# A change to a kernel

A Trainium2 kernel in raw Bass. Each change is traced through the code before it is run; then its result is given, and at the end why.

## The inputs

From the reference program:

~~~python
D_MODEL = 1024
BATCH = 1
SEQ = 1024
DEPTH = 1
ML_H = 4
ML_HD = D_MODEL // 8
ML_W = ML_H * ML_HD
ML_CONV = 4
ML_CHUNK = 64
ATT_H = 8
ATT_KV = 2
ATT_HD = 64
ATT_W = ATT_H * ATT_HD
WINDOW = 128
ATT_BLOCK = WINDOW
ROPE_THETA = 10000.0
MIX_W = ML_W + ATT_W
IN_COLS = 4 * ML_W + 2 * ML_H + ATT_W + 2 * ATT_KV * ATT_HD
D_FF = 2816
FFN_CONV = 3
N_MOD = 6
RMS_EPS = 1e-6
HEAD_DIM = 64
N_Q_HEADS = 8
N_KV_HEADS = 2
Q_PER_KV = N_Q_HEADS // N_KV_HEADS
ATTN_WIDTH = N_Q_HEADS * HEAD_DIM
KV_WIDTH = N_KV_HEADS * HEAD_DIM
ROPE_PAIRS = HEAD_DIM // 4
Q_BLOCK = 128
POOL_WINDOWS = (2, 4, 8, 16)
N_POOL_GROUPS = len(POOL_WINDOWS)
POOL_WIDTH = D_MODEL - ATTN_WIDTH
POOL_GROUP_DIM = POOL_WIDTH // N_POOL_GROUPS
MIX_WIDTH = ATTN_WIDTH + POOL_WIDTH
IN_WIDTH = ATTN_WIDTH + 2 * KV_WIDTH + POOL_WIDTH
D_FF_2 = ((8 * D_MODEL // 3 + 255) // 256) * 256
GRID_W = 64
EPS = 1e-6
_drawn_inputs = setup_inputs
def setup_inputs(seed=0):
    out = dict(first_inputs(seed))
    for name, value in second_inputs(seed + 1).items():
        if name != "x":
            out[name + "_2"] = value
    return out
def setup_inputs(seed=0):
    import zlib
    import numpy as np
    out = dict(_drawn_inputs(seed))
    spreads = {}
    factors = {'pre_mix_g': 3.751,
     'ml_conv_b': 8.0,
     'ml_i_b': 200.0,
     'ml_norm_g': 7.46,
     'attn_sinks': 8.0,
     'attn_norm_g': 4.042,
     'post_mix_g': 3.787,
     'pre_ffn_g': 2.773,
     'ffn_conv_b': 6.994,
     'post_ffn_g': 3.962,
     'norm1_g_2': 2.774,
     'q_norm_g_2': 8.0,
     'k_norm_g_2': 8.0,
     'pool_b_2': 6.442,
     'pool_scale_2': 3.127,
     'norm2_g_2': 7.709}
    for name, (base, spread) in spreads.items():
        noise = np.random.default_rng([zlib.crc32(name.encode()), seed]).standard_normal(out[name].shape)
        drawn = base * np.exp(spread * noise) if base else spread * noise
        out[name] = __import__('jax').numpy.asarray(drawn.astype(out[name].dtype))
    for name, factor in factors.items():
        out[name] = (out[name] * factor).astype(out[name].dtype)
    return out
~~~

## The kernel

This version passes the check below. Parts that the changes do not touch are left out, as marked.

~~~python
import math
from contextlib import ExitStack
import concourse.bass as bass
from concourse import mybir
F32 = mybir.dt.float32
F32R = mybir.dt.float32r
ALU = mybir.AluOpType
ACT = mybir.ActivationFunctionType
AX = mybir.AxisListType
P = 128
D = 1024
T = 1024
DK = D // P
NB = T // P
HALF = 512
FF = 2816
FT = FF // P
# ... lines 18 to 23 left out
RING = 4
RAW = 2
# ... lines 26 to 34 left out
T_FF2 = T_OUT2 + DK
# ... lines 36 to 48 left out
class At:
    def __init__(self, off, i=None, per=0):
        self.off, self.i, self.per = off, i, per
    def __add__(self, k):
        return At(self.off + k, self.i, self.per)
    def val(self, mul=1, add=0):
        return self.off * mul + add if self.i is None else self.i * (self.per * mul) + (self.off * mul + add)
    def half(self, mul=1, add=0):
        return At(self.off // 2, self.i, self.per // 2).val(mul, add)
# ... lines 58 to 67 left out
class Chain:
    def __init__(self, eng, sem, start):
        self.eng, self.sem, self.n, self.box = eng, sem, start[0], start
# ... lines 71 to 74 left out
    def wait(self, back=0):
# ... lines 76 to 80 left out
def block_kernel(nc, a, out):
    ctx = ExitStack()
    with ctx:
# ... lines 84 to 86 left out
        def sem(name):
            if name not in sems:
                sems[name] = cleared.pop() if cleared else ctx.enter_context(nc.semaphore(name))
            return sems[name]
# ... lines 91 to 97 left out
        identF = sb("identF", [P, P])
# ... lines 99 to 109 left out
        with nc.sbuf_tensor("row_hi", [P, RING * D], F32) as row_hi:
            pass
        whi = sb("whi", [P, RING, D], F32R)
        with nc.sbuf_tensor("row_lo", [P, RING * D], F32) as row_lo:
            pass
        wlo = sb("wlo", [P, RING, D], F32R)
        with nc.sbuf_tensor("chunk_work", [P, DK * T], F32) as chunk_work:
            pass
        hhi = sb("hhi", [P, DK, T], F32R)
        with nc.sbuf_tensor("lead_work", [P, DK * T], F32) as lead_work:
# ... lines 120 to 125 left out
        with nc.sbuf_tensor("arena_lead", [P, (FREE_KB - 32 - ATT_KB) * 256], F32), \
             nc.sbuf_tensor("query_operand", [P, ATT_KB * 256], F32R) as att_r, \
             nc.sbuf_tensor("hid_hi", [P, 4, T], F32R) as hidhi, \
             nc.sbuf_tensor("hid_lo", [P, 4, T], F32R) as hidlo:
            pass
        arena = sb("arena", [P, FREE_KB * 256])
        def ar(kb, *shape):
            n = 1
            for s in shape:
                n *= s
            v = arena[:, kb * 256:kb * 256 + n]
            if len(shape) == 2:
                return v.rearrange("p (a b) -> p a b", b=shape[1])
            return v
        ps = [ctx.enter_context(nc.psum_tensor(f"ps{i}", [P, T], F32)) for i in range(4)]
        up, down = ps[0:2], ps[2:4]
# ... lines 142 to 146 left out
        hi_done, lo_done = sem("weights_hi"), sem("weights_lo")
        used = sem("tiles_multiplied")
        up_free = sem("up_free")
# ... lines 150 to 218 left out
        def product(pe, acc, w):
            s = w.off % RING
            pe.wait_ge(lo_done, w.val(add=1 + RAW))
            for hf in range(2):
                tok = slice(hf * HALF, (hf + 1) * HALF)
                for k in range(DK):
                    ws = slice(k * P, (k + 1) * P)
# ... lines 226 to 230 left out
        def half(h):
            return slice(h * HALF, (h + 1) * HALF)
        def product_by_tiles(pe, acc, w, between, passed=None):
            s = w.off % RING
            pe.wait_ge(lo_done, w.val(add=1 + RAW))
            for k in range(DK):
                if k in between:
                    between[k]()
                ws = slice(k * P, (k + 1) * P)
# ... lines 240 to 248 left out
        def product_half(acc, w, h, ks=range(DK)):
            s, tok = w % RING, half(h)
            for k in ks:
                ws = slice(k * P, (k + 1) * P)
# ... lines 253 to 268 left out
        def pair_products(pe, w, op_lo, u0, after_two=None):
# ... lines 270 to 272 left out
            for k in range(DK):
# ... lines 274 to 276 left out
                for t in range(2):
                    s = (w + t) % RING
                    ws = slice(k * P, (k + 1) * P)
# ... lines 280 to 287 left out
        xt = ar(0, DK, T)
# ... lines 289 to 325 left out
        class Norm:
            def __init__(self, name, src, gain, shift, y=None, y_gain=None, x_in=None, x_back=None, given=None, park=True):
                self.name, self.src, self.gain, self.shift = name, src, gain, shift
                self.y, self.y_gain, self.x_in, self.x_back = y, y_gain, x_in, x_back
                self.given, self.park = given, park
                self.sq_done, self.sum_done = sem(name + "_squares"), sem(name + "_sums")
                self.x_sum, self.log_done, self.rstd_done = sem(name + "_added"), sem(name + "_logs"), sem(name + "_rstd")
                self.parked, self.scaled = sem(name + "_x_parked"), sem(name + "_scaled")
                self.op_hi, self.op_lo = sem(name + "_hi"), sem(name + "_lo")
                self.rounds = 2 if y is not None else 1
                self.sums = [given] if y is None else [given, up[0][:, :]]
                self.rstd = [cbuf[:, 2, :], cbuf[:, 3, :]]
            def sp(self, sp):
                if self.park:
                    if self.y is not None:
                        sp.wait_ge(self.x_sum, DK)
                    sp.dma_start(x_park, self.src).then_inc(self.parked, 16)
# ... lines 343 to 366 left out
            def pe(self, pe):
                if self.rounds == 2:
                    for k in range(DK):
                        pe.wait_ge(self.sq_done, k + 1)
                        sum_squares(self.sums[1], cbuf[:, k % 2, :], k == 0, k == DK - 1).then_inc(self.sum_done, 1)
# ... lines 372 to 410 left out
        with nc.Block("setup") as block:
            @block.gpsimd
            def _(pool):
# ... lines 414 to 436 left out
            def _(sp):
# ... lines 438 to 464 left out
            def _(pe):
# ... lines 466 to 502 left out
            def _(act):
# ... lines 504 to 533 left out
            def _(dve):
# ... lines 535 to 562 left out
        class HalfNorm:
            def __init__(self, name, src, gain, shift, full, y=None, y_gain=None, x_in=None, x_back=None,
                         scaled_y=None):
                self.scaled_y = scaled_y
                self.src, self.gain, self.shift, self.full = src, gain, shift, full
                self.y, self.y_gain, self.x_in, self.x_back = y, y_gain, x_in, x_back
                self.rounds = 2 if y is not None else 1
                self.squared = [sem(f"{name}_squares{r}") for r in range(self.rounds)]
                self.added = [sem(f"{name}_squares_added{r}") for r in range(self.rounds)]
                self.summed = [sem(f"{name}_sums{r}") for r in range(self.rounds)]
                self.rstd_done = [sem(f"{name}_rstd{r}") for r in range(self.rounds)]
                self.log_done, self.logs = sem(name + "_logs"), 0
                self.scaled, self.op_hi, self.op_lo = (sem(name + x) for x in ("_scaled", "_hi", "_lo"))
                if self.rounds == 2:
                    self.y_scaled, self.x_sum, self.parked = (sem(name + x) for x in ("_y_scaled", "_added", "_x_parked"))
# ... lines 578 to 681 left out
            def pe_quad(self, pe, w, early=None):
# ... lines 683 to 687 left out
                for h in range(2):
                    tok = half(h)
                    for k in range(DK):
# ... lines 691 to 695 left out
                        for t in range(2):
                            s, o = (w + t) % RING, quad[t][:, tok]
                            ws = slice(k * P, (k + 1) * P)
# ... lines 699 to 816 left out
        def in_act(act):
# ... lines 818 to 822 left out
            for t in range(N_IN):
# ... lines 824 to 855 left out
                else:
                    act.wait_ge(conv, 8)
                    nc.scalar.activation(c, acc, ACT.Sigmoid).then_inc(up_free, 1)
# ... lines 859 to 874 left out
        def in_dve(dve):
# ... lines 876 to 922 left out
            for t in range(N_IN):
# ... lines 924 to 933 left out
                if kind_of(t) == "conv":
                    acc, c = up[t % 2], cbuf[:, t % 4, :]
                    dve.wait_ge(tap, t - 5)
                    for d in (1, 2, 3):
                        if d > 1:
                            dve.wait_ge(conv_step, 2 * (t - 6) + d - 1)
                        nc.vector.scalar_tensor_tensor(out=c[:, d:T], in0=acc[:, 0:T - d], scalar=conv_w(t - 6, 3 - d),
                                                       in1=c[:, d:T], op0=ALU.mult, op1=ALU.add)\
                          .then_inc(up_free if d == 3 else conv_step, 1)
# ... lines 943 to 963 left out
        def in_pool(pool):
# ... lines 965 to 983 left out
            for t in range(18, N_IN):
                pool.wait_ge(up_free, t + 3)
# ... lines 986 to 1011 left out
        c_turned, c_tokens, c_arg, c_exp, c_weights, c_values, c_gain = (
            sem("chunk_" + x) for x in ("turned", "tokens", "exponents", "exps", "weights", "values", "gains"))
        c_main, c_update, c_out = (sem("chunk_" + x) for x in ("outputs", "update", "out_turned"))
# ... lines 1015 to 1063 left out
        def chunk_act(act, keys):
            def tokens(c):
# ... lines 1066 to 1070 left out
                nc.scalar.activation(value_tok[c % 2][:, :, 0:P], ps_v, ACT.Copy).then_inc(c_tokens, 1)
# ... lines 1072 to 1104 left out
        def chunk_pe(pe, keys):
# ... lines 1106 to 1147 left out
            pe.wait_ge(up_free, N_IN)
            turn(0)
            turn(1)
            pe.wait_ge(up_free, N_IN + 2)
# ... lines 1152 to 1163 left out
        def chunk_dve(dve, keys):
# ... lines 1165 to 1184 left out
            def numerators(c):
# ... lines 1186 to 1189 left out
                for i in range(2):
                    nc.vector.tensor_copy(n[:, 2 * i:2 * i + 2, :],
                                          up[i].rearrange("p (a b) -> p a b", b=HALF)[:, :, 0:VA]).then_inc(c_den, 1)
# ... lines 1193 to 1250 left out
        def attention(name, full, stage, ka, va):
# ... lines 1252 to 1280 left out
            S = {x: sem(f"{name}_{x}") for x in names}
            sink_neg, sink_pos = down[1][:, HALF:HALF + 8], down[1][:, HALF + 8:HALF + 16]
            class Keys:
                def act_key(self, act, g, r):
                    nc.scalar.activation(khh[64 * r:64 * r + 64, g, pad:kn], ka[64 * g:64 * g + 64, :],
                                         ACT.Copy).then_inc(S["keys"], 1)
# ... lines 1287 to 1289 left out
                def turned(self):
                    return down[0][:, :].rearrange("p (c g d) -> p c g d", g=2, d=64)
                def act_values(self, act):
                    act.wait_ge(S["vturned"], 1)
                    nc.scalar.activation(vall[:, pad // P:, :, 64:128], self.turned(), ACT.Copy).then_inc(S["vhi"], 1)
# ... lines 1295 to 1314 left out
                def pe(self, pe):
                    for c in range(NB):
                        mm = nc.tensor.transpose(down[0][:, c * P:(c + 1) * P], va[:, c * P:(c + 1) * P], identF[:, :])
                    mm.then_inc(S["vturned"], 1)
            lead = stage(Keys())
# ... lines 1320 to 1365 left out
            q_in = [[sem(f"{name}_queries{j}_{b}") for b in range(2)] for j in range(parts)]
            first_block = At(0)
            with nc.Block(name) as block:
                @block.sync
                def _(sp):
                    def fetch(n):
                        q = qsts[n.off % 2].rearrange("p j s t -> p (j s t)").bitcast(F32)
                        w = 1024 // parts
                        src = q_parts[:, bass.ds(n.val(), 1), :, :, :].rearrange("p n j s t -> p (n j s t)")
                        ge(sp, S["scores"], unit(n, 0), -per_n)
                        if n.off == 1:
                            sp.wait_ge(S["scores"], 1)
                        for j in range(parts):
                            if full and n.off == 0 and n.i is None:
                                lead.sp_query(sp, j)
                            sp.dma_start(q[:, j * w:(j + 1) * w], src[:, j * w:(j + 1) * w]).then_inc(q_in[j][n.off % 2], 16)
                    def body(n, more):
                        if more:
                            fetch(n + 1)
                    lead.sp(sp)
                    query_blocks(sp, lambda: fetch(At(0)), body)
                @block.scalar
                def _(act):
# ... lines 1389 to 1406 left out
                    def body(n, more):
                        for e in range(per_n):
# ... lines 1409 to 1415 left out
                            for h in range(2):
                                act.wait_ge(S["turned"], u.val(2, h + 1))
                                nc.scalar.activation(half_of(pths[(e // units) % 2], e, h), half_src(h),
                                                     ACT.Copy).then_inc(S["p_hi"], 1)
# ... lines 1420 to 1435 left out
                    def copy_out(gr):
                        act.wait_ge(S["pv"], gr.val(add=1))
                        ge(act, S["out"], gr)
                        nc.scalar.activation(otmp[0:64, :], ps_o[side(gr)][64:128, :], ACT.Copy).then_inc(S["out_copy"], 1)
                    query_blocks(act, ahead, body)
                @block.gpsimd
                def _(pool):
# ... lines 1443 to 1467 left out
                def _(pe):
                    def scores(n, e, first=False):
                        n, e = norm(n, e)
                        u = unit(n, e)
                        if full and e % 2 == 0 or e == 0:
                            pe.wait_ge(q_in[e // 2][n.off % 2], n.half(16, 16))
# ... lines 1474 to 1497 left out
                    def turn(n, e):
                        u, sl = unit(n, e), e % 2
                        pe.wait_ge(S["scaled"], u.val(add=1))
                        for h in range(2):
# ... lines 1502 to 1507 left out
                            mm.then_inc(S["turned"], 1)
                    def values(gr, g, last, keys=range(nkc)):
# ... lines 1510 to 1512 left out
                        if not full:
                            pe.wait_ge(S["band"], gr.half(1, 1))
# ... lines 1515 to 1561 left out
                def _(dve):
# ... lines 1563 to 1579 left out
                    def reciprocals(n, e):
# ... lines 1581 to 1584 left out
                        if not full:
                            nc.vector.tensor_tensor(su, su, sk, ALU.add).then_inc(S["sum"], 1)
                            dve.wait_ge(S["sum"], u.val(add=1))
# ... lines 1588 to 1633 left out
        class FirstLead:
            def __init__(self, keys):
                self.keys = keys
            def sp(self, sp):
                in_sp(sp)
                chunk_sp(sp)
            def act(self, act):
                in_act(act)
                chunk_act(act, self.keys)
                self.keys.act_values(act)
                act.wait_ge(c_done, NB)
                for i in range(2):
                    act.wait_ge(spilled[i], 64)
# ... lines 1647 to 1650 left out
            def pe(self, pe):
                in_pe(pe)
                self.last_turn = chunk_pe(pe, self.keys)
                pe.wait_ge(c_num, NB)
            def pe_second(self, pe):
                self.last_turn()
            def dve(self, dve):
                in_dve(dve)
                chunk_dve(dve, self.keys)
                dve.wait_ge(c_done, NB)
# ... lines 1661 to 1663 left out
        class Mix:
            def __init__(self):
                self.squared, self.summed, self.log_done, self.rstd_done = (
                    sem("mix_" + x) for x in ("squares", "sums", "logs", "rstd"))
                self.product = sem("mix_products")
                self.op_hi, self.op_lo = sem("mix_hi"), sem("mix_lo")
            def tile(self, j):
                return hml[:, j, :] if j < 4 else qa[:, j - 4, :]
            def act(self, act):
                def hi(j):
                    nc.scalar.activation(hhi[:, j, :], self.tile(j), ACT.Copy).then_inc(self.op_hi, 1)
# ... lines 1675 to 1697 left out
            def dve(self, dve):
                def lo(j):
                    dve.wait_ge(self.op_hi, j + 1)
                    nc.vector.tensor_tensor(hlo[:, j, :], self.tile(j), hhi[:, j, :].bitcast(F32), ALU.subtract)\
                      .then_inc(self.op_lo, 1)
                for j in range(4):
                    lo(j)
                for t in range(2):
                    split_lo(dve, At(T_OUT + t + AHEAD))
                dve.wait_ge(self.rstd_done, 1)
                for i in range(5):
                    if i < 4:
                        nc.vector.scalar_tensor_tensor(out=qa[:, i, :], in0=qa[:, i, :], scalar=par_col("attn_norm_g", i),
                                                       in1=cbuf[:, 0, :], op0=ALU.mult, op1=ALU.mult).then_inc(self.product, 1)
                    if i >= 1:
                        lo(3 + i)
        y1 = ar(32, DK, T)
        x_back1 = sem("x_back1")
        class OutProjection:
            def __init__(self, name, base, lead, norm, back):
                self.base, self.lead, self.norm, self.back = base, lead, norm, back
                self.u0 = n_up[0]
                n_up[0] += DK
                self.first_half = sem(name + "_first_halves")
            def sp(self, sp):
                sp.wait_ge(self.lead.op_lo, DK)
                sp.dma_start(xt, x_park).then_inc(self.back, 16)
                for t in range(4, DK + 4):
                    load(sp, At(self.base + t), tile_source(At(self.base + t)))
            def pe(self, pe):
                norm, base = self.norm, self.base
                self.lead.pe_pair(pe, base, self.u0)
                for t in (2, 3):
                    pe.wait_ge(up_free, self.u0 + t + 1)
                    product(pe, up[t % 2], At(base + t))
                for i in range(4):
                    if i < 2:
                        pe.wait_ge(up_free, self.u0 + 4 + i + 1)
                    pe.wait_ge(lo_done, base + 4 + i + 1 + RAW)
# ... lines 1737 to 1746 left out
        class OutFirst(OutProjection):
# ... lines 1748 to 1751 left out
            def act(self, act):
                norm, base = self.norm, self.base
                self.lead.act(act)
                for t in range(4):
# ... lines 1756 to 1758 left out
                    self.take(act, t, 0, up[t % 2]).then_inc(up_free, 1)
# ... lines 1760 to 1764 left out
                def second(i):
                    multiplied(act, At(base + 4 + i))
                    self.take(act, 4 + i, 1, quad[i]).then_inc(up_free, 1)
# ... lines 1768 to 1790 left out
            def dve(self, dve):
                norm, base = self.norm, self.base
                self.lead.dve(dve)
                for t in range(2, 6):
                    split_lo(dve, At(base + t + AHEAD))
                def split(i):
                    split_lo(dve, At(base + DK + i))
                norm.dve_y(dve, 0, range(0, 4))
                split(0)
                norm.dve_y(dve, 0, range(4, 8))
                split(1)
                norm.dve_y(dve, 0, range(8, DK + 1))
                split(2)
                norm.dve_operands(dve, 0, range(0, 5))
                split(3)
                norm.dve_operands(dve, 0, range(5, DK + 1))
                norm.dve_y(dve, 1, range(DK + 1))
                norm.dve_operands(dve, 1, range(DK + 1))
# ... lines 1809 to 1811 left out
                norm.add_squares(pool, 1, 0, range(1, 4))
                norm.add_squares(pool, 0, 1, range(4, 5))
                norm.add_squares(pool, 1, 0, range(4, 7))
                norm.add_squares(pool, 0, 1, range(5, 7))
                norm.add_squares(pool, 1, 1, range(1, 7))
        norm_ffn = HalfNorm("norm_ffn", xt, lambda k: coef_col(2, k), lambda k: mod[:, 24 + k:25 + k], 4, y=y1,
                            y_gain=lambda k: coef_col(1, k), x_in=xt, x_back=x_back1,
                            scaled_y=[[down[i][:, half(h)] for i in range(2)] for h in range(2)])
        w_out = OutFirst("w_out", T_OUT, Mix(), norm_ffn, x_back1)
# ... lines 1821 to 1833 stand in the diff
                with loop.Fori(0, trips) as i:
                    for k in range(2):
                        middle(At(1 + k, i, 2))
                if tail:
                    middle(At(groups - 2))
                last()
            def tail_rows():
                return [tile_no(At(groups - 1), 4), tile_no(At(groups - 1), 5)] + last_tiles()
            def tail_bank(n):
                return down[n // 2 % 2][:, half(n % 2)]
            def tail_add(dve, n):
                fo, tok = n % DK, half(n // DK)
                dve.wait_ge(B["sum"], n + 1)
                nc.vector.tensor_tensor(y[:, fo, tok], y[:, fo, tok], tail_bank(n), ALU.add).then_inc(B["added"], 1)
# ... lines 1848 to 1853 left out
            def evacuated(eng, g, k):
                if g.off == 0 and k >= 2:
                    eng.wait_ge(F["late"], k - 1)
                else:
                    eng.wait_ge(up_free, up_no(g, k).val(add=u0 + 3 - (2 if g.off else 0)))
            def evac_sem(g, k):
                return F["late"] if g.off == 0 and k >= 2 else up_free
# ... lines 1861 to 1866 left out
            def last_tiles():
                return [At(base + N_FF - 2 + k) for k in range(2)]
            def sp_program(sp):
# ... lines 1870 to 1874 left out
                def last():
                    if tail:
                        middle(At(groups - 1))
                    ahead = (4, 2) if tail else (6, 0)
                    for k in range(ahead[0]):
                        w = base + N_FF - 2 + k
                        if w < N_TILES:
                            fetch(At(w))
                    if tail:
                        sp.wait_ge(used, tail_rows()[0].off + RING)
                        sp.dma_start(x_back, x_park).then_inc(tail.x_back, 16)
# ... lines 1886 to 1891 stand in the diff
                        norm.park(sp)
                each_group(first, sp, middle, last)
            def pe_program(pe):
                def ups(g):
                    for k in range(4):
                        pe.wait_ge(up_free, up_no(g, k).val(add=u0 - 1))
                        product(pe, up[k % 2], tile_no(g, k))
                def first():
                    lead.pe(pe)
                    norm.pe_quad(pe, base)
                def last():
                    if tail:
# ... lines 1904 to 1910 stand in the diff
                        fo, tok = n % DK, half(n // DK)
                        s, p, o = rows[r].off % RING, (2 + r) % 4, tail_bank(n)
                        ws = slice(fo * P, (fo + 1) * P)
                        nc.tensor.matmul(o, whi[:, s, ws], hidhi[:, p, tok], start=(r == 0), stop=False)
                        nc.tensor.matmul(o, whi[:, s, ws], hidlo[:, p, tok], start=False, stop=False)
                        mm = nc.tensor.matmul(o, wlo[:, s, ws], hidhi[:, p, tok], start=False, stop=(r == 3))
                        if ending:
                            mm.then_inc(B["sum"], 1)
                        return mm
                    def bank_free(n):
                        if n < 4:
                            pe.wait_ge(F["dfree"], 8 * (groups - 2) + 1 + n // 2)
                        else:
                            pe.wait_ge(B["added"], n - 3)
                    for since in (0, 4):
                        for n in range(since, since + 4):
                            bank_free(n)
                            if n == 0:
                                for w in rows[0:2]:
                                    pe.wait_ge(lo_done, w.off + 1 + RAW)
                                pe.wait_ge(F["plo"], FT - 2)
                            part(n, 0, False)
                            part(n, 1, False)
                        for n in range(since, since + 4):
                            if n == 0:
                                for w in rows[2:4]:
                                    pe.wait_ge(lo_done, w.off + 1 + RAW)
                                pe.wait_ge(F["plo"], FT)
# ... lines 1939 to 1953 left out
                def downs(g, rows):
                    pe.wait_ge(F["plo"], pair_no(g, 1).val(add=1))
                    for w in rows:
                        pe.wait_ge(lo_done, w.val(add=1 + RAW))
                    for fo in range(DK):
                        d = At(8 * g.off + fo, g.i, 16 if g.i is not None else 0)
                        pe.wait_ge(F["dfree"], d.val(add=1))
                        for hf in range(2):
                            tok = slice(hf * HALF, (hf + 1) * HALF)
                            for r, w in enumerate(rows):
                                s, p = w.off % RING, 2 * (g.off % 2) + r
                                ws = slice(fo * P, (fo + 1) * P)
                                o = down[fo % 2][:, tok]
                                nc.tensor.matmul(o, whi[:, s, ws], hidhi[:, p, tok], start=(r == 0), stop=False)
                                nc.tensor.matmul(o, whi[:, s, ws], hidlo[:, p, tok], start=False, stop=False)
                                mm = nc.tensor.matmul(o, wlo[:, s, ws], hidhi[:, p, tok], start=False, stop=(r == 1))
                        if fo == DK - 1:
                            mm.then_inc(used, 2)
                        else:
                            mm.then_inc(F["dsum"], 1)
                def middle(g):
                    ups(g)
                    downs(g + (-1), [tile_no(g, 4), tile_no(g, 5)])
                each_group(first, pe, middle, last)
            def act_program(act):
                def tile(g, k):
# ... lines 1980 to 1983 left out
                    acc, c = (up[k % 2] if g.off else quad[k])[:, :], cb(p, k % 2)
                    if conv_gelu:
                        ge0 = p.off >= 2
                        if ge0:
                            act.wait_ge(F["plo"], p.val(add=-1))
                        nm = FT * (k % 2)
                        nc.scalar.activation(c, acc, ACT.Identity, scale=ff_par("ffn_conv_w2", p, nm),
                                             bias=ff_par("ffn_conv_b", p, nm)).then_inc(F["tap"], 1)
                        if k % 2 == 0:
                            evacuated(act, g, k)
                            nc.scalar.activation(c, c, ACT.Gelu_apprx_tanh).then_inc(F["act"], 1)
                    elif k % 2 == 0:
                        if p.off >= 2:
                            act.wait_ge(F["plo"], p.val(add=-1))
                        nc.scalar.activation(c, acc, ACT.Silu).then_inc(evac_sem(g, k), 1)
                def pair_hi(g, k):
                    p = pair_no(g, k // 2)
                    act.wait_ge(F["prod"], p.val(add=1))
                    nc.scalar.activation(hidhi[:, p.off % 4, :], cb(p, 1), ACT.Copy).then_inc(F["phi"], 1)
                def first():
                    lead.act(act)
# ... lines 2005 to 2008 left out
                def middle(g):
                    for k in range(4):
                        tile(g, k)
                        if k == 1:
                            pair_hi(g, k)
                    for k in range(4, 6):
                        split_hi(act, tile_no(g, k) + AHEAD)
                    pair_hi(g, 3)
                def last():
# ... lines 2018 to 2023 stand in the diff
                    def squares(h, k):
                        act.wait_ge(B["added"], h * DK + k + 1)
                        tail.square(act, 0, k, h, y[:, k, :])
                    def split(i, part):
                        split_hi_half(act, At(next_w + i), part, B["sum"], DK + 4, B["early_hi"])
                    for k in range(DK):
                        squares(0, k)
                    tail.act_rstd(act, 0, 0)
                    tail.x_squares(act, 0, range(0, 1))
# ... lines 2033 to 2054 left out
                    split_hi(act, At(next_w + 2))
                    tail.x_squares(act, 1, range(0, 2))
                    split_hi(act, At(next_w + 3))
# ... lines 2058 to 2061 left out
            def dve_program(dve):
                def tile(g, k):
# ... lines 2064 to 2066 left out
                    acc, c = up[k % 2] if g.off else quad[k], cb(p, k % 2)
                    if conv_gelu:
                        nm = FT * (k % 2)
                        dve.wait_ge(F["tap"], t.val(add=1))
                        nc.vector.scalar_tensor_tensor(out=c[:, 1:T], in0=acc[:, 0:T - 1],
                                                       scalar=ff_par("ffn_conv_w01", p, 2 * FT + nm), in1=c[:, 1:T],
                                                       op0=ALU.mult, op1=ALU.add).then_inc(F["step"], 1)
                        dve.wait_ge(F["step"], t.val(add=1))
# ... lines 2075 to 2077 left out
                    elif k % 2 == 1:
                        multiplied(dve, w)
                        evacuated(dve, g, k - 1)
                        if p.off >= 2:
                            dve.wait_ge(F["plo"], p.val(add=-1))
                        nc.vector.tensor_tensor(c, acc[:, :], cb(p, 0), ALU.mult).then_inc(evac_sem(g, k), 1)
                        evacuated(dve, g, k)
                        dve.sem_inc(F["prod"], 1)
                def pair_product(g, k):
                    if conv_gelu:
                        p = pair_no(g, k // 2)
                        dve.wait_ge(F["act"], p.val(add=1))
                        evacuated(dve, g, k)
                        nc.vector.tensor_tensor(cb(p, 1), cb(p, 1), cb(p, 0), ALU.mult).then_inc(F["prod"], 1)
                def pair_lo(g, k):
                    p = pair_no(g, k // 2)
                    dve.wait_ge(F["phi"], p.val(add=1))
                    nc.vector.tensor_tensor(hidlo[:, p.off % 4, :], cb(p, 1), hidhi[:, p.off % 4, :].bitcast(F32),
                                            ALU.subtract).then_inc(F["plo"], 1)
                def add_down(g, rows, fos=range(DK)):
                    for fo in fos:
                        if fo == DK - 1:
                            dve.wait_ge(used, rows[1].val(add=1 + RING))
                        else:
                            dve.wait_ge(F["dsum"], At(7 * g.off + fo, g.i, 14 if g.i is not None else 0).val(add=1))
                        nc.vector.tensor_tensor(y[:, fo, :], y[:, fo, :], down[fo % 2][:, :], ALU.add)\
                          .then_inc(F["dfree"], 1)
                def first():
                    lead.dve(dve)
# ... lines 2107 to 2111 left out
                    dve.wait_ge(F["late"], 2)
                    dve.sem_inc(F["dfree"], 2)
                    if conv_gelu:
                        dve.wait_ge(F["zero"], 1)
                def middle(g):
                    rows = [tile_no(g, 4), tile_no(g, 5)]
# ... lines 2118 to 2122 left out
                    add_down(g + (-1), rows, range(0, 2))
                    pair_product(g, 3)
                    split_lo(dve, rows[0] + AHEAD)
                    add_down(g + (-1), rows, range(2, 3))
                    split_lo(dve, rows[1] + AHEAD)
                    add_down(g + (-1), rows, range(3, 4))
                    pair_lo(g, 3)
                    add_down(g + (-1), rows, range(4, DK))
                def last():
# ... lines 2132 to 2138 stand in the diff
                        tile(g, k)
                        if k == 1:
                            pair_product(g, k)
                            pair_lo(g, k)
                    pair_product(g, 3)
                    pair_lo(g, 3)
                    split_lo(dve, rows[2])
                    split_lo(dve, rows[3])
                    def add(n):
                        if n == 2 * DK - 1:
                            dve.wait_ge(used, next_w + RING)
                            nc.vector.tensor_tensor(y[:, DK - 1, half(1)], y[:, DK - 1, half(1)], tail_bank(n), ALU.add)\
                              .then_inc(B["added"], 1)
                        else:
                            tail_add(dve, n)
                    def split(i, part):
                        split_lo_half(dve, At(next_w + i), part, B["early_hi"], i + 1, B["early_lo"])
# ... lines 2156 to 2179 left out
                    split_lo(dve, At(next_w + 2))
                    tail.dve_y(dve, 1, range(2, 5))
                    split_lo(dve, At(next_w + 3))
# ... lines 2183 to 2185 left out
            def pool_program(pool):
                lead.pool(pool)
                if conv_gelu:
                    pool.wait_ge(norm.scaled, 2 * DK)
                    pool.wait_ge(norm.parked, 32)
                    nc.gpsimd.memset(y[:, :, :], 0.0).then_inc(F["zero"], 1)
# ... lines 2192 to 2220 left out
        class Pooling:
            def __init__(self):
                self.loaded, self.given, self.step, self.mean = (
                    sem("pool_" + x) for x in ("in", "given", "steps", "means"))
                self.product_done, self.biased, self.steps = sem("pool_out"), sem("pool_bias"), 0
            def sp(self, sp):
                sp.dma_start(edge_t, a["edge"]).then_inc(self.loaded, 16)
                sp.dma_start(pool_wt, a["pool_w_2"][0].rearrange("g c d -> c g d")).then_inc(self.loaded, 16)
# ... lines 2229 to 2270 left out
            def pe(self, pe):
                for g in (2, 3):
                    pe.wait_ge(self.biased, g - 1)
                    self.product(g)
            def act(self, act, g):
                act.wait_ge(self.product_done, g + 1)
                nc.scalar.activation(pool_u[:, g, :], down[g % 2][:, :], ACT.Identity, bias=coef[:, 32 + g:33 + g],
                                     scale=par_col("pool_scale_2", g)).then_inc(self.biased, 1)
# ... lines 2279 to 2282 left out
        tables, squared, summed, logs, roots, normed, turned, stepped, q_hi, q_lo, passed = (
# ... lines 2284 to 2288 left out
        class SecondInput:
            def __init__(self, keys):
                self.keys = keys
# ... lines 2292 to 2295 left out
            def sp(self, sp):
                ffn1.sp(sp)
                sp.wait_ge(used, T_IN2 + RING)
                pooling.sp(sp)
                sp.dma_start(cos_t, a["rope"][:, 2, :]).then_inc(tables, 16)
                sp.dma_start(sin_t, a["rope"][:, 3, :]).then_inc(tables, 16)
                for t in range(4, N_IN2 + 4):
                    load(sp, At(t + T_IN2), tile_source(At(t + T_IN2)))
                    if t >= 11:
                        self.store(sp, t - 11)
# ... lines 2306 to 2321 left out
            def rotate(self, pe, n):
# ... lines 2323 to 2328 left out
                mm.then_inc(turned, 1)
            def pe(self, pe):
                ffn1.pe(pe)
                norm1_2.pe_quad(pe, T_IN2, ffn1.early)
                for t in range(4, N_IN2):
                    pe.wait_ge(up_free, in2_base + t + 1)
# ... lines 2335 to 2347 left out
                pe.wait_ge(up_free, in2_base + 8 + 3)
            def pe_second(self, pe):
                pe.wait_ge(up_free, in2_base + 9 + 3)
# ... lines 2351 to 2358 left out
            def query_hi(self, act, j):
# ... lines 2360 to 2363 left out
                nc.scalar.activation(self.hi_part(j).bitcast(F32R), self.row_of(5 + j), ACT.Copy).then_inc(q_hi, 1)
            def act(self, act):
                ffn1.act(act)
                act.wait_ge(norm1_2.parked, 32)
                for t in range(N_IN2):
# ... lines 2369 to 2383 left out
                    if t in POOLED2:
                        g = (t - 1) % 8 % 4
                        nc.scalar.activation(padded[g][:, 8:8 + T], acc, ACT.Copy)
                        nc.scalar.activation(pool_u[:, g, :], acc, ACT.Copy).then_inc(up_free, 1)
                        act.wait_ge(up_free, in2_base + t + 3)
                        act.sem_inc(pooling.given, 1)
                    else:
                        nc.scalar.activation(self.row_of(t), acc, ACT.Copy).then_inc(up_free, 1)
                    if t in ROPED2:
                        n = ROPED2.index(t)
                        act.wait_ge(up_free, in2_base + t + 3)
# ... lines 2395 to 2410 left out
            def rope(self, dve, n):
# ... lines 2412 to 2414 left out
                dve.wait_ge(turned, n + 1)
# ... lines 2416 to 2423 left out
            def dve(self, dve):
                ffn1.dve(dve)
                for t in range(N_IN2):
                    if t >= 2:
                        split_lo(dve, At(t + T_IN2 + AHEAD))
                    if t == 5:
                        self.head_norm(dve, 0)
                    if t == 6:
                        self.rope(dve, 0)
                    if t >= 7:
                        self.query_lo(dve, t - 7)
                    if t >= 6:
                        self.head_norm(dve, t - 5)
                    if 6 <= t < 9:
                        self.rope(dve, t - 5)
                dve.wait_ge(passed, 4)
                self.keys.dve_keys(dve, 0)
                self.keys.dve_keys(dve, 1)
                self.rope(dve, 4)
# ... lines 2443 to 2468 left out
        class Operands:
            def __init__(self):
                self.op_hi, self.op_lo = sem("mix2_hi"), sem("mix2_lo")
# ... lines 2472 to 2476 left out
            def act(self, act):
                def hi(j):
                    if j >= 4:
                        act.wait_ge(pooling.biased, j - 3)
                    nc.scalar.activation(hhi[:, j, :], self.tile(j), ACT.Copy).then_inc(self.op_hi, 1)
                hi(0)
                hi(1)
                pooling.act(act, 0)
                pooling.act(act, 1)
                for j in range(2, 6):
                    hi(j)
                pooling.act(act, 2)
                pooling.act(act, 3)
                hi(6)
                hi(7)
                for t in range(2):
                    split_hi(act, At(T_OUT2 + t + AHEAD))
            def dve(self, dve):
                for j in range(DK):
                    dve.wait_ge(self.op_hi, j + 1)
                    nc.vector.tensor_tensor(hlo[:, j, :], self.tile(j), hhi[:, j, :].bitcast(F32), ALU.subtract)\
                      .then_inc(self.op_lo, 1)
                for t in range(2):
                    split_lo(dve, At(T_OUT2 + t + AHEAD))
        class OutSecond(OutProjection):
            def act(self, act):
# ... lines 2503 to 2505 left out
                def squares(t, h):
                    if t < 4:
                        act.wait_ge(up_free, self.u0 + t + 3)
                    elif h == 0:
                        act.wait_ge(self.first_added, t - 3)
                    else:
                        act.wait_ge(up_free, self.u0 + t + 3)
# ... lines 2513 to 2537 left out
            def dve(self, dve):
                norm, base = self.norm, self.base
                self.lead.dve(dve)
                def add(t, h):
                    tok = slice(0, T) if t < 4 else half(h)
                    acc = up[t % 2] if t < 4 else quad[t - 4]
# ... lines 2544 to 2547 left out
                    return nc.vector.tensor_tensor(xt[:, t, tok], xt[:, t, tok], acc[:, tok], ALU.add)
                def split(i):
                    split_lo(dve, At(base + DK + i))
                for t in range(4):
# ... lines 2552 to 2555 left out
                    add(t, 0).then_inc(up_free, 1)
# ... lines 2557 to 2561 left out
                add(4, 1).then_inc(up_free, 1)
                split(0)
                norm.dve_operands(dve, 0, range(3, 6))
                add(5, 1).then_inc(up_free, 1)
                split(1)
                norm.dve_operands(dve, 0, range(6, DK + 1))
                add(6, 1).then_inc(up_free, 1)
                split(2)
                add(7, 1).then_inc(up_free, 1)
                split(3)
                norm.dve_operands(dve, 1, range(DK + 1))
            def pool(self, pool):
                self.norm.add_squares(pool, 0, 0, range(1, 7))
                self.norm.add_squares(pool, 0, 1, range(4, 7))
        x_again = sem("x_again")
# ... lines 2577 to 2583 stand in the diff
                ffn2.sp(sp)
            @block.tensor
            def _(pe):
                ffn2.pe(pe)
            @block.scalar
            def _(act):
                ffn2.act(act)
            @block.vector
            def _(dve):
                ffn2.dve(dve)
# ... lines 2594 to 2622 stand in the diff
        "pool_scale_2", "w_out_2", "norm2_g_2", "w_gate_2", "w_up_2", "w_down_2"]
def position_tables():
    import numpy as _np
    f = _np.float32
    t = _np.arange(T)
    inv = _np.power(f(10000.0), -_np.arange(32, dtype=f) / f(32)).astype(f)
    ang1 = (t.astype(f)[None, :] * inv[:, None]).astype(f)
    one = _np.tile(ang1, (4, 1))
    inv = _np.power(f(10000.0), -_np.arange(16, dtype=f) / f(16)).astype(f)
# ... lines 2632 to 2636 left out
    for g, w in enumerate((2, 4, 8, 16)):
# ... lines 2638 to 2640 left out
def kernel(**inputs):
# ... lines 2642 to 2651 left out
    out = nc.dram_tensor("out", (1, T, D), F32, kind="ExternalOutput").ap()
# ... lines 2653 to 2655 left out
~~~

## The check

Each version is built for the chip and then run in the instruction-level simulator with its race detector on. The run must end, and the outputs must be finite and agree with the reference within bounds. A version can fail by a data race, a semaphore race, a deadlock, NaN or inf, wrong values, a read of memory that it has not written, or a refusal by the build. The simulator fills memory that was never written with NaN and refuses most reads of bytes that still belong to an earlier tile.

## Change 1, to the kernel above

~~~diff
--- before.py
+++ after.py
@@ -1821,13 +1821,15 @@
         class Programs:
             def __init__(self, sp, pe, act, dve, pool, early):
                 self.sp, self.pe, self.act, self.dve, self.pool, self.early = sp, pe, act, dve, pool, early
-        def feed_forward(name, base, y, conv_gelu, lead, norm, tail=None, next_w=None):
+        def feed_forward(name, base, y, conv_gelu, lead, norm, tail=None, next_w=None, finish=None):
             u0 = n_up[0]
             names = ["prod", "phi", "plo", "dsum", "dfree", "late"] + (["tap", "step", "act", "zero"] if conv_gelu else [])
             F = {x: sem(f"{name}_{x}") for x in names}
             groups = FT // 2
             if tail:
                 B = {x: sem(f"{name}_tail_{x}") for x in ("sum", "added", "early_hi", "early_lo")}
+            else:
+                B = {x: sem(f"{name}_tail_{x}") for x in ("sum", "added")}
             def each_group(first, loop, middle, last):
                 first()
                 trips = (groups - (3 if tail else 1)) // 2
@@ -1886,6 +1888,8 @@
                         for k in range(ahead[0], ahead[0] + ahead[1]):
                             fetch(At(base + N_FF - 2 + k))
                         tail.park(sp)
+                    else:
+                        finish.sp(sp)
                 def first():
                     lead.sp(sp)
                     if norm.rounds == 2:
@@ -1904,7 +1908,32 @@
                         ups(At(groups - 1))
                         tail_products()
                     else:
-                        downs(At(groups - 1), last_tiles())
+                        last_products()
+                def last_products():
+                    pe.wait_ge(F["plo"], FT)
+                    for w in last_tiles():
+                        pe.wait_ge(lo_done, w.off + 1 + RAW)
+                    for n in range(2 * DK):
+                        fo, tok, o = n % DK, half(n // DK), tail_bank(n)
+                        if n < 4:
+                            pe.wait_ge(F["dfree"], 8 * (groups - 1) + 1 + n // 2)
+                        else:
+                            pe.wait_ge(B["added"], n - 3)
+                        for r, w in enumerate(last_tiles()):
+                            s, p = w.off % RING, (2 * (groups - 1) + r) % 4
+                            ws = slice(fo * P, (fo + 1) * P)
+                            nc.tensor.matmul(o, whi[:, s, ws], hidhi[:, p, tok], start=(r == 0), stop=False)
+                            nc.tensor.matmul(o, whi[:, s, ws], hidlo[:, p, tok], start=False, stop=False)
+                            mm = nc.tensor.matmul(o, wlo[:, s, ws], hidhi[:, p, tok], start=False, stop=(r == 1))
+                        mm.then_inc(B["sum"], 1)
+                        if n == DK + 1:
+                            pe.wait_ge(up_free, u0 + 4 * groups)
+                            pe.wait_ge(B["added"], DK)
+                        if DK + 1 <= n < DK + 5:
+                            finish.pe(pe, n - DK - 1)
+                    pe.wait_ge(B["added"], 2 * DK)
+                    for b in range(NB // 2, NB):
+                        finish.pe(pe, b)
                 def tail_products():
                     rows = tail_rows()
                     def part(n, r, ending):
@@ -2018,6 +2047,8 @@
                     if tail:
                         middle(At(groups - 1))
                         tail_operands()
+                    else:
+                        finish.act(act)
                 def tail_operands():
                     nc.scalar.preload_act_table_set(LN_EXP)
                     act.wait_ge(F["plo"], FT)
@@ -2132,7 +2163,9 @@
                     if tail:
                         tail_operands()
                     else:
-                        add_down(At(groups - 1), last_tiles())
+                        for n in range(2 * DK):
+                            tail_add(dve, n)
+                        finish.dve(dve)
                 def tail_operands():
                     g, rows = At(groups - 1), tail_rows()
                     for k in range(4):
@@ -2577,7 +2610,37 @@
         norm2_2 = HalfNorm("norm2_2", xt, lambda k: par_col("norm2_g_2", k), None, 4)
         out2 = OutSecond("w_out_2", T_OUT2, Operands(), norm2_2, x_again)
         out2.first_added = sem("w_out_2_first_added")
-        ffn2 = feed_forward("ffn2", T_FF2, xt, False, out2, norm2_2)
+        rows = chunk_work[:, :].rearrange("p (b d) -> p b d", d=D)
+        out_v = out[0].rearrange("(b p) d -> b p d", p=P)
+        class Output:
+            def __init__(self):
+                self.turned, self.copied, self.stored = sem("out_turned"), sem("out_copied"), sem("out_stored")
+                self.other = sem("out_other_half")
+            def pe(self, pe, b):
+                if b >= 2:
+                    pe.wait_ge(self.copied, b - 1)
+                if b >= NB // 2 + 2:
+                    pe.wait_ge(self.other, b - NB // 2 - 1)
+                for k in range(DK):
+                    mm = nc.tensor.transpose(up[b % 2][:, k * P:(k + 1) * P], xt[:, k, b * P:(b + 1) * P], identF[:, :])
+                mm.then_inc(self.turned, 1)
+            def act(self, act):
+                for b in range(NB):
+                    wide = slice(0, T) if b < NB // 2 else half(0)
+                    act.wait_ge(self.turned, b + 1)
+                    nc.scalar.activation(rows[:, b, wide], up[b % 2][:, wide], ACT.Copy).then_inc(self.copied, 1)
+            def dve(self, dve):
+                for b in range(NB // 2, NB):
+                    dve.wait_ge(self.turned, b + 1)
+                    nc.vector.tensor_copy(rows[:, b, half(1)], up[b % 2][:, half(1)]).then_inc(self.other, 1)
+            def sp(self, sp):
+                for b in range(NB):
+                    sp.wait_ge(self.copied, b + 1)
+                    if b >= NB // 2:
+                        sp.wait_ge(self.other, b - NB // 2 + 1)
+                    sp.dma_start(out_v[b], rows[:, b, :]).then_inc(self.stored, 16)
+                sp.wait_ge(self.stored, 16 * NB)
+        ffn2 = feed_forward("ffn2", T_FF2, xt, False, out2, norm2_2, finish=Output())
         with nc.Block("ffn2") as block:
             @block.sync
             def _(sp):
@@ -2594,29 +2657,6 @@
             @block.gpsimd
             def _(pool):
                 ffn2.pool(pool)
-        o_turn, o_copy, o_out = sem("out_turned"), sem("out_copied"), sem("out_stored")
-        rows = ar(32, NB, D)
-        out_v = out[0].rearrange("(b p) d -> b p d", p=P)
-        with nc.Block("output") as block:
-            @block.tensor
-            def _(pe):
-                for b in range(NB):
-                    if b >= 2:
-                        pe.wait_ge(o_copy, b - 1)
-                    for k in range(DK):
-                        mm = nc.tensor.transpose(up[b % 2][:, k * P:(k + 1) * P], xt[:, k, b * P:(b + 1) * P], identF[:, :])
-                    mm.then_inc(o_turn, 1)
-            @block.scalar
-            def _(act):
-                for b in range(NB):
-                    act.wait_ge(o_turn, b + 1)
-                    nc.scalar.activation(rows[:, b, :], up[b % 2][:, :], ACT.Copy).then_inc(o_copy, 1)
-            @block.sync
-            def _(sp):
-                for b in range(NB):
-                    sp.wait_ge(o_copy, b + 1)
-                    sp.dma_start(out_v[b], rows[:, b, :]).then_inc(o_out, 16)
-                sp.wait_ge(o_out, 16 * NB)
 _INS = ["x", "c", "w_ada", "b_ada", "pre_mix_g", "w_in", "ml_conv_w", "ml_conv_b", "ml_i_b", "ml_f_b", "ml_norm_g",
         "attn_sinks", "attn_norm_g", "w_out", "post_mix_g", "pre_ffn_g", "w_up", "ffn_conv_w", "ffn_conv_b",
         "w_down", "post_ffn_g", "norm1_g_2", "w_in_2", "q_norm_g_2", "k_norm_g_2", "pool_w_2", "pool_b_2",
~~~

### Trace

1. Hunks in order.
- `feed_forward` gains `finish`; without a tail it makes semaphores `B["sum"]` and `B["added"]`.
- SP `last` calls `finish.sp(sp)` when there is no tail.
- PE `last` replaces `downs(At(groups - 1), last_tiles())` by `last_products()`: four `down` half banks, `hidhi`/`hidlo`, `whi`/`wlo`, waits on `plo`, `lo_done`, `dfree`, `B["added"]`, `up_free`, and transposes through `finish.pe`.
- ACT `last` calls `finish.act`.
- DVE `last` replaces `add_down` by 16 `tail_add` calls, then `finish.dve`.
- The new class `Output` has semaphores `out_turned`, `out_copied`, `out_stored`, `out_other_half`, and `rows` now views `chunk_work`.
- The separate "output" block goes, with its `rows = ar(32, NB, D)`.

2. Constants: FT = 22, groups = 11, DK = NB = 8. With no tail, `trips` = (11-1)//2 = 5, so `middle` runs g = 1..10 and handles downs 0..9. `last` handles downs 10.

3. Are the operand slots those that hold group 10's hidden tiles? `pair_hi` writes `hidhi[:, p.off % 4, :]`. Group 10 arrives as `At(2, i, 2)`; `downs` would read `2 * (g.off % 2) + r` = 0, 1. The new `(2 * (groups - 1) + r) % 4` gives 20%4 = 0 and 21%4 = 1. The same slots result. `pe.wait_ge(F["plo"], FT)` is 22, the count after pairs 0..21, so both hi and lo parts exist. Each weight tile is gated by `lo_done >= w.off + 1 + RAW`, the formula of `downs`. This closes.

4. First banks: `dfree` starts with `dve.sem_inc(F["dfree"], 2)`, then gains 8 per group over 10 groups, ending at 82. n = 0, 1 use `down[0]` and wait for 8*10+1+0 = 81, reached by group 9's fo = 6, the last reader of `down[0]`. n = 2, 3 use `down[1]` and wait for 82, reached by fo = 7. Exact, and reachable.

5. Bank reuse: n = 4 writes `down[0]` half 0 and waits `added >= 1`, incremented by `tail_add` 0, which read that bank. n = 9 (`down[0]` half 1, previous user n = 5) waits 6, after add 5. n = 15 waits 12, after add 11, its bank's reader. Each half of a `[P, T]` F32 tensor is one 2 KiB bank. The six matmuls of one n are consecutive, with `start=(r == 0)` on the first group-opening product and `stop=(r == 1)` last; the second and third products of r = 0 have start False. For r = 1 the first product has start False. No two groups are open in one bank.

6. DVE read-modify-write of `y`: the Trainium skill's VectorE page says its drain does not make a same-engine read-after-write safe, so a semaphore path is needed. `add_down` for group 9, fo = 7, raises `dfree` to 82. PE waits for 82 at n = 2, and `tail_add(7)` waits `sum >= 8`, incremented by a later PE product. For fo = 0..5 the earlier writes lie below 81, which n = 0 awaits; fo = 6 is at 81 itself. Second-half adds n = 8..15 touch other tokens and follow the same waits. Ordered.

7. Does the removed increment of `used` by 2 leave a waiter? The old waiter was `dve.wait_ge(used, rows[1].val(add=1 + RING))` in `add_down(At(groups - 1), ...)`, removed with it. SP fetches in `last` only for `w < N_TILES`; if ffn2 ends the weight list these are the final tiles, whose ring slots wait on earlier tiles. The definition of `N_TILES` and the body of `fetch` are left out, but that part of SP is unaltered, and no new load is added.

8. The `up` banks before transposes: `up_free` is counted from `evacuated`. Group 0 puts k = 2, 3 on `late`, so later groups' target is `up_no(g, k) + u0 + 1`. `up_no` is left out; the printed `ups` wait and the `OutProjection` waits (`u0 + t + 1` before, `u0 + t + 3` after) fit 4g + k. For g = 10, k = 3 that is u0 + 44, and `u0 + 4 * groups` is u0 + 44. So PE waits until ACT's Silu reads and DVE's multiplies of `up` have all completed, and the value is reachable.

9. Transpose of the first token half: after n = 9 PE waits `added >= DK` = 8, so adds 0..7, all fo of half 0, have landed. `finish.pe` runs with b = 0, 1, 2, 3 after n = 9, 10, 11, 12. Block 3 reads tokens 384..511, inside half 0. Adds 8.. write tokens 512 and up. No overlap. After n = 15, `added >= 16` precedes b = 4..7, which read the second half.

10. Can these waits cycle? At n = 9, added 8 needs sum 8, already issued. At n = 11, b = 2 waits `copied >= 1`; ACT has finished `middle(10)`, since `plo` was 22, and sits in `finish.act`. At n = 12, b = 3 waits `copied >= 2`. DVE needs only `sum`, so it never waits on a transpose before its 16 adds are over. It then waits `turned >= 5`, raised by b = 4 after added 16. For b = 4, `copied >= 3`. No cycle.

11. Reuse of `up` by the outputs: b = 4 rewrites `up[0]` after copied 3, the full-width copy of b = 2. b = 5 waits copied 4, full copy of b = 3. b = 6 waits copied 5 and `other >= 1`: ACT's half 0 and DVE's half 1 of b = 4. b = 7 waits copied 6 and other 2. ACT and DVE read simultaneously, but half 0 and half 1 are separate banks; the Trainium skill's PSUM page requires banks or quadrants to differ between engines, and they do. PE meanwhile writes the other `up` pair.

12. `rows` on `chunk_work`: 8*1024 F32 is 32 KiB per partition. `hhi` is declared right after `chunk_work` is released, with the same size, and so stands on its bytes. Does a write of `rows[:, 0, :]` overwrite an operand still in use? `hhi` feeds the `ups` products. All of these precede `last_products` on PE, and the skill's TensorE page says matmuls start and complete in program order. ACT writes only after `turned >= 1`, incremented by a transpose behind them. DVE's earlier reads of `hhi` for the low operand precede PE's use through the operand semaphores; those norm lines are partly omitted. `last_products` itself reads `hidhi`, `hidlo`, `whi`, `wlo`, not `hhi`. `rows` does not overlap `xt`, which starts at `ar(0, DK, T)` in the arena. Closed.

13. Stores: b < 4 needs `copied >= b + 1` with ACT's full width; b >= 4 also waits `other >= b - 3`, so b = 4 waits 1 and b = 7 waits 4. Every byte of `rows[:, b, :]` is written before its DMA. The shared `stored` is awaited only at 16*8 = 128, when all have landed.

14. Legality: PSUM reads are by ACT and DVE only, into SBUF F32; PE transposes use the same operands as before. `half`, `rows`, `out_v` are in the enclosing scope, and `rows` inside other functions is local. Semaphores grow by three; `sem` may take from `cleared`, and the total is left out, so a limit cannot be counted.

15. The removed block boundary ordered everything between ffn2 and output. Its work is replaced by `added` for `xt`, `up_free` for `up`, and PE order plus `turned` for `hhi`. The riskiest new access is ACT's write to `rows[:, 0, :]` on the `hhi` bytes during the down products, closed by `act.wait_ge(self.turned, b + 1)`. No fault was found, so a pass is forecast, with the semaphore total and unseen lines as remaining doubt.

Verdict before the run: it passes the check (chance of passing: 85 in 100).

### Result

The version passed the check. It also gave the right result on a Trainium2 chip.

## Why change 1 passed

A near version failed with a data race:

~~~text
RaceCondition: Single-core race (core 0)
WRITE(arena) without proper synchronization with prior op READ(hid_hi) which is PE instruction #10585, but this WRITE is only synchronized with PE instructions through #10570.
Prior Instruction I-12488 :  PE Matmult wait:S[ffn2_tail_added]>=10 out=[dt.float32@ps2_set+512:[[1024, 128], [1, 512]]] in=[dt.float32r@hid_hi_set+512:[[4096, 128], [1, 512]], dt.float32r@whi_set+2688:[[4096, 128], [1, 128]]] start_tensor_calc=True stop_tensor_calc=False tile_size=(128, 128) tile_position=(0, 0) 
[cut]
~~~

From that version to this one:

~~~diff
--- before.py
+++ after.py
@@ -2611,5 +2611,5 @@
         out2 = OutSecond("w_out_2", T_OUT2, Operands(), norm2_2, x_again)
         out2.first_added = sem("w_out_2_first_added")
-        rows = ar(32, NB, D)
+        rows = chunk_work[:, :].rearrange("p (b d) -> p b d", d=D)
         out_v = out[0].rearrange("(b p) d -> b p d", p=P)
         class Output:
~~~

The output transposes now run between the last down products, so the row buffer is written while `hidhi` is still read. The danger is its address.

The near version kept `rows = ar(32, NB, D)`. Its message is `WRITE(arena)` against `READ(hid_hi)`. The `arena` allocation covers the bytes where `hid_hi` and `hid_lo` stand, because `hid_hi` was laid out in its tail.

The prior instruction waits for `ffn2_tail_added` >= 10, so n = 13: bank `down[0]`, half 1, pair slot 0, first product. The write is ordered only through PE #10570. Products n = 12 (6) and block 3's transposes (8) make 14 instructions, and #10585 is the next, so the write is likely ACT's copy of block 2. It waits only for `turned` and cannot cover later products.

The new line puts `rows` in `chunk_work`, on the bytes of `hhi`. The printed `last_products` reads `hidhi`, `hidlo`, `whi` and `wlo`, never `hhi`. The products that read `hhi` come earlier on PE; the TensorE page states that matmuls complete in program order, so `act.wait_ge(self.turned, b + 1)` covers them. Before the change, `ar(32, NB, D)` was safe because the separate `nc.Block("output")` came after ffn2. The rule comes from the code and the message: a wait protects only reads issued before its increment.

The trace in hindsight. Step 12 decided it: it asked whose bytes `rows` occupies and who still reads them, and found that `last_products` leaves `hhi` alone. Its reuse order, together with steps 9 to 11, covers the interleaving. Step 8 rests on the left-out `up_no`: a starting count of u0 + 2 plus 2 + 40 increments gives u0 + 44, in line with its target, and the run ended. Step 12 leaned on partly omitted norm lines for DVE's reads of `hhi`, and step 14 could not count the semaphore total; the pass settles both for the simulator and the build. The chip result was also right.

To carry over. When a tail stage is moved into the block of the stage before it, list every tensor that shares the bytes of its buffer and check that each remaining read or write of them is complete before the increment on which the buffer's writer waits.
